# A change to a kernel

A Trainium2 kernel in raw Bass. Each change is traced through the code before it is run; then its result is given, and at the end why.

## The inputs

From the reference program:

~~~python
D_MODEL = 1024
BATCH = 1
SEQ = 256
DEPTH = 2
HEAD_DIM = 64
N_MIX_HEADS = D_MODEL // HEAD_DIM
CONV_WIDTH = D_MODEL // 4
CONV_GROUPS = CONV_WIDTH // HEAD_DIM
RET_HEADS = (N_MIX_HEADS - CONV_GROUPS) // 2
MOBA_HEADS = N_MIX_HEADS - CONV_GROUPS - RET_HEADS
RET_WIDTH = RET_HEADS * HEAD_DIM
MOBA_WIDTH = MOBA_HEADS * HEAD_DIM
IN_COLS = 4 * RET_WIDTH + 3 * MOBA_WIDTH + 3 * CONV_WIDTH
CONV_K = 3
RET_CHUNK = 128
MOBA_BLOCK = 256
MOBA_TOPK = 3
MOBA_Q_CHUNK = 16
REL_BUCKETS = 32
REL_MAX_DIST = 128
ROPE_BASE = 10000.0
D_FF = 256 * ((8 * D_MODEL // 3 + 255) // 256)
DN_ALPHA = (2.0 * DEPTH) ** 0.25
DN_BETA = (8.0 * DEPTH) ** -0.25
LN_EPS = 1e-5
F32 = jnp.float32
CTX_LEN = 256
GRID_W = 64
N_Q_HEADS = 8
N_KV_HEADS = 2
GQA_GROUP = N_Q_HEADS // N_KV_HEADS
Q_WIDTH = N_Q_HEADS * HEAD_DIM
KV_WIDTH = N_KV_HEADS * HEAD_DIM
CONV_WIDTH_2 = D_MODEL - Q_WIDTH
CONV_KERNEL = 31
IN_COLS_2 = Q_WIDTH + 2 * KV_WIDTH + 2 * CONV_WIDTH_2
Q_BLOCK = 128
def setup_inputs(seed=0):
    out = dict(first_inputs(seed))
    for name, value in second_inputs(seed + 1).items():
        if name != "x":
            out[name + "_2"] = value
    return out
def setup_inputs(seed=0):
    import zlib
    import numpy as np
    out = dict(_drawn_inputs(seed))
    spreads = {}
    factors = {'rel_bias': 3.522,
     'q_gain_2': 8.0,
     'k_gain_2': 8.0,
     'conv_b_2': 3.861,
     'ln_g_2': 4.602,
     'ln_b_2': 5.14,
     'beta_attn_2': 5.265,
     'beta_conv_2': 5.383,
     'final_g_2': 2.825}
    for name, (base, spread) in spreads.items():
        noise = np.random.default_rng([zlib.crc32(name.encode()), seed]).standard_normal(out[name].shape)
        drawn = base * np.exp(spread * noise) if base else spread * noise
        out[name] = __import__('jax').numpy.asarray(drawn.astype(out[name].dtype))
    for name, factor in factors.items():
        out[name] = (out[name] * factor).astype(out[name].dtype)
    return out
~~~

## The kernel

This version passes the check below. Parts that the changes do not touch are left out, as marked.

~~~python
from contextlib import ExitStack
import concourse.bass as bass
import numpy as np
from concourse import mybir
F32 = mybir.dt.float32
I32 = mybir.dt.int32
U32 = mybir.dt.uint32
ALU = mybir.AluOpType
ACT = mybir.ActivationFunctionType
AX = mybir.AxisListType.X
P = 128
D = 1024
S = 256
TT = S // P
DK = D // P
L = 2
HD = 64
# ... lines 18 to 27 left out
QW, KVW = QH * HD, KVH * HD
# ... lines 29 to 32 left out
EH, EK, TOPK = 8, 128, 16
# ... lines 34 to 54 left out
class Groups:
    def __init__(self):
        self.n, self.at = 0, {}
    def mark(self, *name):
        self.n += 1
        self.at[name] = self.n
        return 1
    def of(self, *name):
        return self.at[name]
class Banks:
    def __init__(self, pe, banks):
        self.pe, self.banks, self.i, self.read_out = pe, banks, 0, {}
    def take(self, sem, value):
        b = self.banks[self.i % len(self.banks)]
        self.i += 1
        self.hold(b, sem, value)
        return b
# ... lines 72 to 75 left out
        self.banks, self.i = [x for x in self.in_turn() if x != b], 0
    def put_back(self, b):
        self.banks, self.i = [b] + self.in_turn(), 0
# ... lines 79 to 96 left out
def program(nc, A, out):
    with ExitStack() as ctx:
# ... lines 99 to 117 left out
        groups_done = sem("groups_done")
# ... lines 119 to 145 left out
        act_out_ready = sem("act_out_ready")
        merged_ready = sem("merged_ready")
# ... lines 148 to 152 left out
        picksT_ready = sem("picksT_ready")
        keysT_ready = sem("keysT_ready")
        score_read = sem("score_read")
# ... lines 156 to 187 left out
        XT = sbuf("XT", [P, DK, S])
        CT = sbuf("CT", [P, DK, S])
        ROWS = sbuf("ROWS", [P, RING, D])
# ... lines 191 to 195 left out
        DOT = sbuf("DOT", [P, TT, PICKS])
        ONE = sbuf("ONE", [1, 32])
        SC = DOT[:].rearrange("p t n -> p (t n)").rearrange("p (k m) -> p k m", k=DK)
# ... lines 199 to 208 left out
        PS = ctx.enter_context(nc.psum_tensor("PS", [P, 8, 512], F32))
# ... lines 210 to 215 left out
        def wslot(s, k, n):
            return W[:, s, 0:k * n].rearrange("p (k n) -> p k n", k=k)
        def dve_chain(dve):
            count = Count()
            def link(ins):
                ins.then_inc(dve_step, 1)
                dve.wait_ge(dve_step, count.next())
            link.count = count
            return link
        def transposes(pe, banks, groups, name, src, n_k, sem_, base, width=P):
            for j in range(0, n_k, 2):
                b = banks.take(sem_, base + j // 2 + 1)
# ... lines 228 to 231 left out
                ins.then_inc(groups_done, groups.mark(name, j // 2))
                groups.at[name, j // 2, "bank"] = b
        def matmul_rows(pe, b, cols, lhs, rhs, n_k, start=True, stop=True):
            for k in range(n_k):
                ins = nc.tensor.matmul(PS[:, b, cols[0]:cols[1]], lhs(k), rhs(k),
                                       start=start and k == 0, stop=stop and k == n_k - 1)
            return ins
        def weights_in(pe, chunk, first=0):
            if first and chunk < WS:
                pe.wait_ge(first_loaded[chunk], 16 * first)
            else:
                pe.wait_ge(weights_loaded[chunk % WS], 16 * (chunk // WS + (0 if first else 1)))
        CHUNKS2 = [("w_in_2", 0, 512), ("w_in_2", 512, 256), ("w_in_2", 768, 512), ("w_in_2", 1280, 512),
                   ("w_o_2", 0, 512), ("w_o_2", 512, 512), ("peer_wq_2", 0, 512), ("peer_wq_2", 512, 512)]
        def first_load(sp, c, layer):
            if layer < L:
                name, n = "w_in", 512
                sp.dma_start(wslot(c, DK, n), wview(name, layer, c * 512, n)).then_inc(first_loaded[c], 16)
            else:
                name, o, n = CHUNKS2[c]
                sp.dma_start(wslot(c, DK, n), wview(name, 0, o, n)).then_inc(first_loaded[c], 16)
# ... lines 253 to 268 left out
        def mod_pe(pe, banks, groups, g, first):
            pe.wait_ge(mod_loaded[g % 2], 16 * ((g - first) // 2 + 1))
            pe.wait_ge(mod_bias_loaded, 16 * (g - first + 1))
# ... lines 272 to 281 left out
            ins.then_inc(groups_done, groups.mark("mod", g))
            groups.at["mod", g, "bank"] = b
        def mod_act(act, groups, g, first):
# ... lines 285 to 287 left out
            nc.scalar.copy(MODS[:, g % 2, :], PS[:, groups.at["mod", g, "bank"], 0:MODW]).then_inc(mod_read, 1)
            act.wait_ge(mod_read, g - first + 1)
# ... lines 290 to 297 left out
        with ExitStack() as ph:
# ... lines 299 to 305 left out
            with nc.Block() as block:
                groups = Groups()
                @block.tensor
                def _(pe):
# ... lines 310 to 318 left out
                    nc.tensor.matmul(PS[0:MOBA_H, b, 0:2 * S - 1], REL[:], BUCK[:], start=True,
                                     stop=True).then_inc(groups_done, groups.mark("rel"))
# ... lines 321 to 324 left out
                    for h in range(MOBA_H):
                        b = banks.take(score_read, h + 1)
                        nc.tensor.matmul(PS[:, b, 0:3 * P], flip, HANK[:, h, :], start=True,
                                         stop=True).then_inc(groups_done, groups.mark("bias", h))
                        groups.at["bias", h, "bank"] = b
                @block.sync
                def _(sp):
# ... lines 332 to 343 left out
                def _(act):
                    act.wait_ge(inputs_loaded, 4 * 16)
                    nc.scalar.activation(SCS[:], SCR[:], ACT.Silu).then_inc(silu_ready, 1)
                    act.wait_ge(groups_done, groups.of("rel"))
                    nc.scalar.copy(RELT[:], PS[0:MOBA_H, 1, 0:2 * S - 1]).then_inc(act_step, 1)
# ... lines 349 to 357 left out
                    for h in range(MOBA_H):
                        act.wait_ge(groups_done, groups.of("bias", h))
                        nc.scalar.copy(BIAS[:, h, :], PS[:, groups.at["bias", h, "bank"], 0:3 * P]).then_inc(score_read, 1)
                    act.wait_ge(score_read, MOBA_H)
# ... lines 362 to 365 left out
                def _(dve):
# ... lines 367 to 374 left out
                    nc.vector.tensor_copy(SC[:, :, 0:2], PS[:, 0, 0:16].rearrange("p (w k) -> p k w", w=2)).then_inc(cols_ready, 1)
            phase_end()
        def stream_buffers(ph, latent):
# ... lines 378 to 385 left out
            B["GAIN"] = sbuf("GAIN", [P, 2, HD], at=ph)
# ... lines 387 to 392 left out
            AR = ROWS[:].rearrange("p k d -> p (k d)")
            B["U"] = AR[:, 0:2048].rearrange("p (j s) -> p j s", j=8)
            B["PAD"] = AR[:, 2048:2048 + 4 * (S + 2 * HALO)].rearrange("p (j s) -> p j s", j=4)
            B["PR"] = AR[:, 4096:5120].rearrange("p (i n) -> p i n", i=2)
# ... lines 397 to 403 stand in the diff
            B["KPT"] = B["QR"][:].rearrange("p t n -> p (t n)")[:, 0:1024].rearrange("p (h k) -> p h k", h=EH)
            B["KEYS"] = B["PROJ"][:].rearrange("p t n -> p (t n)")[:, 0:1024]
            B["TV"] = sbuf("TV", [P, 2 * EH, TOPK], at=ph)
            B["TI"] = sbuf("TI", [P, 2 * EH, TOPK], U32, at=ph)
            B["TF"] = sbuf("TF", [P, 2 * EH, TOPK], at=ph)
            B["BV"] = sbuf("BV", [P, EH, TOPK], at=ph)
            B["BJ"] = sbuf("BJ", [P, EH, TOPK], U32, at=ph)
            B["J"] = sbuf("J", [P, 2, PICKS], U32, at=ph)
            B["JF"] = sbuf("JF", [P, 2, PICKS], at=ph)
            B["EI"] = sbuf("EI", [P, 2 + TT, PICKS], at=ph)
            B["SUM"] = sbuf("SUM", [P, 2, TT * QH], at=ph)
# ... lines 415 to 420 stand in the diff
            banks = Banks(pe, [0, 1, 2, 3, 4, 5])
            nk = 2 * S if latent else S
            pe.wait_ge(rows_loaded, 16 * 5)
            b = banks.take(cols_ready, 1)
            for j in range(CW2 // P):
                nc.tensor.transpose(PS[:, b, j * 34:j * 34 + 34], B["COLR"][:, j * P:(j + 1) * P], ident[0:34, 0:34])
            nc.tensor.transpose(PS[:, b, 136:152], B["MODR"][:], ident[0:16, 0:16]).then_inc(
                groups_done, groups.mark("cols"))
            pe.wait_ge(norm_ready, TT)
            transposes(pe, banks, groups, "xT", lambda t, k: CT_tok(B)[:, t, k * P:(k + 1) * P], DK, xT_ready, 0)
            pe.wait_ge(xT_ready, 4)
            for c, (o, n) in enumerate(((0, 512), (512, 256))):
                weights_in(pe, c, first)
                for t in range(TT):
                    b = banks.take(proj_ready, c * TT + t + 1)
                    matmul_rows(pe, b, (0, n), lambda k: XT[:, k, t * P:(t + 1) * P],
                                lambda k: wslot(c, DK, n)[:, k, :], DK).then_inc(
                        groups_done, groups.mark("proj", c, t))
                    groups.at["proj", c, t, "bank"] = b
            for j in range(8):
# ... lines 441 to 444 left out
                matmul_rows(pe, b, (0, S), lambda k: wslot(c, DK, 512)[:, k, (j % 4) * P:(j % 4 + 1) * P],
                            lambda k: XT[:, k, :], DK).then_inc(groups_done, groups.mark("u", j))
# ... lines 447 to 456 left out
            for i in range(n + 3):
                if i < n:
# ... lines 459 to 461 left out
                    nc.tensor.matmul(PS[:, b, 0:nk], B["QT"][q0:q0 + HD, h // 2, t * P:(t + 1) * P],
                                     B["KT"][q0:q0 + HD, h // (QH // KVH), 0:nk], start=True, stop=True
                                     ).then_inc(groups_done, groups.mark("score", i))
                    groups.at["score", i, "bank"] = b
                for k in range(3 * i, min(3 * i + 3, TAPS2)):
# ... lines 467 to 470 left out
                    if k == TAPS2 - 1:
                        ins.then_inc(groups_done, groups.mark("conv"))
                if beside and i in MOD_STEPS:
                    beside(banks, 1 + MOD_STEPS.index(i))
                if i == CONV_STEP:
                    pe.wait_ge(conv_ready, 2)
                    banks.put_back(5)
                    for t in range(TT):
# ... lines 479 to 481 left out
                        ins.then_inc(groups_done, groups.mark("convT", t))
                        groups.at["convT", t, "bank"] = b
                if 2 <= i < n + 2:
                    j = i - 2
                    pe.wait_ge(probs_ready, j + 1)
                    b = banks.take(probsT_ready, j + 1)
                    for kb in range(nb):
                        ins = nc.tensor.transpose(PS[:, b, kb * P:(kb + 1) * P], B["PR"][:, j % 2, kb * P:(kb + 1) * P], ident)
                    ins.then_inc(groups_done, groups.mark("pT", j))
                    groups.at["pT", j, "bank"] = b
                if i >= 3:
                    j = i - 3
                    t, h = divmod(j, QH)
                    pe.wait_ge(probsT_ready, j + 1)
                    kv = h // (QH // KVH)
                    for kb in range(nb):
                        ins = nc.tensor.matmul(PS[:, 6 + t, h * HD:(h + 1) * HD], B["PT"][:, j % 2, kb * P:(kb + 1) * P],
# ... lines 499 to 505 stand in the diff
                for c in range(2):
                    if t == 0:
                        weights_in(pe, 4 + c, first)
                    b = banks.take(y_read, t * 2 + c + 1)
                    matmul_rows(pe, b, (0, 512), lambda k: CT[:, 4 + k, t * P:(t + 1) * P],
                                lambda k: wslot(c, DK, 512)[:, 4 + k, :], 4).then_inc(groups_done, groups.mark("y", c, t))
                    groups.at["y", c, t, "bank"] = b
            pe.wait_ge(late_rows_loaded, 16 * 2)
            for g in range(2):
                b = banks.take(keysT_ready, g + 1)
                for h in range(4):
                    o = (g * 4 + h) * P
# ... lines 518 to 524 stand in the diff
                for c in range(2):
                    b = banks.take(mix_read, t * 2 + c + 1)
# ... lines 527 to 545 stand in the diff
                    b = banks.take(xT_ready, 4 + t * 2 + j + 1)
                    for k in range(4):
                        o = (4 * j + k) * P
                        ins = nc.tensor.transpose(PS[:, b, k * P:(k + 1) * P], H[:, t, o:o + P], ident)
# ... lines 550 to 567 stand in the diff
        def stream_sp(sp, groups, B, l, who, beside=None, first=0):
            m = mod_dram[l][who:who + 1]
            sp.dma_start(B["MODR"][:], m[:, 0:2 * D].rearrange("o (k p) -> (o k) p", p=P)).then_inc(rows_loaded, 16)
            sp.dma_start(B["COLR"][0:TAPS2, :], A["conv_w_2"][l]).then_inc(rows_loaded, 16)
            for i, name in enumerate(("conv_b_2", "beta_attn_2", "beta_conv_2")):
                sp.dma_start(B["COLR"][TAPS2 + i:TAPS2 + i + 1, :], A[name].rearrange("(o l) n -> l o n", o=1)[l]
                             ).then_inc(rows_loaded, 16)
            for c in range(0 if first else WS):
                name, o, n = CHUNKS2[c]
                sp.dma_start(wslot(c, DK, n), wview(name, l, o, n)).then_inc(weights_loaded[c], 16)
            for i, name in enumerate(("q_gain_2", "k_gain_2")):
                sp.dma_start(B["GAIN"][:, i, :], A[name].rearrange("(o l) n -> l o n", o=1)[l].to_broadcast([P, HD])
                             ).then_inc(inputs_loaded, 16)
            for i, name in enumerate(("ln_g_2", "ln_b_2")):
# ... lines 582 to 586 left out
            def late_chunk(c):
                name, o, n = CHUNKS2[c]
                sp.dma_start(wslot(c % WS, DK, n), wview(name, l, o, n)).then_inc(weights_loaded[c % WS], 16)
# ... lines 590 to 601 left out
        def root(act, n, i, scale, e):
            act.wait_ge(stat_ready, i + 1)
            nc.scalar.activation(rt[:, i % 2, 0:n], st[:, i % 2, 0:n], ACT.Sqrt, bias=eps[:, e:e + 1],
                                 scale=scale).then_inc(root_ready, 1)
        def stream_act(act, groups, B, l, latent, beside=None):
            nk = 2 * S if latent else S
            def bank(*name):
                act.wait_ge(groups_done, groups.of(*name))
                return groups.at[name + ("bank",)]
            root(act, TT, 0, 1.0 / D, 1)
            act.wait_ge(cols_ready, 1)
            for j in range(DK // 2):
                b = bank("xT", j)
                for k in range(2):
                    ins = nc.scalar.activation(XT[:, 2 * j + k, :], PS[:, b, k * S:(k + 1) * S], ACT.Identity,
                                               bias=B["MODC"][:, 2 * j + k:2 * j + k + 1],
                                               scale=B["MODC"][:, 8 + 2 * j + k:9 + 2 * j + k])
                ins.then_inc(xT_ready, 1)
            for c, (o, n) in enumerate(((0, 512), (512, 256))):
                for t in range(TT):
                    b = bank("proj", c, t)
                    nc.scalar.copy(B["PROJ"][:, t, o:o + n], PS[:, b, 0:n]).then_inc(proj_ready, 1)
# ... lines 624 to 631 left out
            for j in range(3):
# ... lines 633 to 636 left out
                else:
                    nc.scalar.copy(B["KT"][:, :, nk - S:nk], PS[:, b, :].rearrange("p (k s) -> p k s", k=KVH)
                                   ).then_inc(qkT_ready, 1)
            n = TT * QH
            def columns_in(name, k0, beta):
                for j in range(2):
                    b = bank(name, j)
                    for k in range(2 * j, 2 * j + 2):
                        ins = nc.scalar.activation(CT[:, k0 + k, :], PS[:, b, (k % 2) * S:(k % 2 + 1) * S], ACT.Copy,
                                                   scale=B["COLC"][:, k, beta:beta + 1])
                    ins.then_inc(catT_ready, 1)
            for i in range(n + 2):
                if beside and i - 1 in MOD_STEPS:
                    beside(1 + MOD_STEPS.index(i - 1))
                if i == CONV_STEP - 1:
                    act.wait_ge(groups_done, groups.of("conv"))
# ... lines 653 to 661 stand in the diff
                        act.wait_ge(groups_done, groups.of("pT", i - 2))
                    nc.scalar.activation(B["PR"][:, i % 2, 0:nk], PS[:, groups.at["score", i, "bank"], 0:nk], ACT.Exp,
                                         bias=B["NMAX"][:, i:i + 1], accum_out=B["SUM"][:, 0, i:i + 1]
                                         ).then_inc(probs_ready, 1)
                if i >= 2:
# ... lines 667 to 670 left out
                    nc.scalar.copy(B["PT"][:, j % 2, 0:nk], PS[:, b, 0:nk]).then_inc(probsT_ready, 1)
# ... lines 672 to 674 left out
            for t in range(TT):
                for c in range(2):
                    b = bank("y", c, t)
                    nc.scalar.activation(H[:, t, c * 512:(c + 1) * 512], PS[:, b, :], ACT.Copy, scale=ri[:, 1, t:t + 1]).then_inc(y_read, 1)
            for g in range(2):
                b = bank("keys", g)
                nc.scalar.copy(B["KPT"][:, 4 * g:4 * g + 4, :].rearrange("p h k -> p (h k)"), PS[:, b, :]
# ... lines 682 to 685 left out
            for t in range(TT):
                for j in range(2):
                    b = bank("hT", t, j)
                    nc.scalar.copy(XT[:, 4 * j:4 * j + 4, t * P:(t + 1) * P], PS[:, b, :].rearrange("p (k s) -> p k s", k=4)
# ... lines 690 to 703 stand in the diff
            b = (6, 2)[t]
            return PS[:, b:b + 2, :].rearrange("p n d -> p (n d)")
        def copy_h(t):
            nc.scalar.copy(h_of(t), H[:, t, :]).then_inc(h_copied, 1)
        def softmax_act(act, B, t, h0, h1, done):
            act.wait_ge(act_in_ready, 2 + done)
            e = B["EI"][:, 2 + t, h0 * TOPK:h1 * TOPK]
            nc.scalar.activation(e, e, ACT.Exp).then_inc(act_out_ready, 1)
        def diag(k):
            side = (CT if k < 16 else XT)[:].rearrange("p k s -> p (k s)")
            return side[:, (k % 16) * P:(k % 16 + 1) * P]
        def stream_pool(pool, groups, B):
            pool.wait_ge(cols_ready, 1)
            for k in range(TAPS2):
                if k in (0, 16):
                    pool.wait_ge(groups_done, groups.of(*{0: ("xT", DK // 2 - 1), 16: ("u", 7)}[k]))
                nc.gpsimd.tensor_scalar(diag(k), ident, B["COLC"][:, 3, k:k + 1], None, ALU.mult).then_inc(diag_ready, 1)
        def stream_dve(dve, link, groups, B, SRC, l, latent):
# ... lines 722 to 762 left out
            if latent:
                cos, sin = angles(C_COS2), angles(C_SIN2)
                for a, b in ((0, 8), (8, 10)):
# ... lines 766 to 771 left out
                    for half, (f1, f2, op) in enumerate(((cb, sb_, ALU.subtract), (sb_, cb, ALU.add))):
                        nc.vector.tensor_tensor(t1, q1, f1, ALU.mult)
                        link(nc.vector.tensor_tensor(t2, q2, f2, ALU.mult))
                        if a == 0:
                            dst = [B["QR"][:, :, 0:QW].rearrange("p t (h d) -> p t h d", h=n)[:, :, :, half * 32:half * 32 + 32]]
                        else:
                            dst = [kdst[:, :, :, c, half * 32:half * 32 + 32] for c in range(2)]
# ... lines 779 to 809 left out
            def conv_norm(step):
# ... lines 811 to 816 left out
                elif step == 1:
                    r = inverse(2, TT)
                    for t in range(TT):
                        nc.vector.tensor_scalar(B["Y"][:, t, :], PS[:, groups.at["convT", t, "bank"], :], B["BN"][:, t, 6:7], r[:, t:t + 1],
                                                ALU.subtract, ALU.mult).then_inc(conv_read, 1)
                else:
                    dve.wait_ge(conv_read, TT)
                    link(nc.vector.tensor_tensor(B["Y"], B["Y"], B["LNR"][:, 0:1, :].to_broadcast([P, TT, CW2]), ALU.mult))
                    nc.vector.tensor_tensor(B["Y"], B["Y"], B["LNR"][:, 1:2, :].to_broadcast([P, TT, CW2]), ALU.add).then_inc(act_in_ready, 1)
            for i in range(n):
                dve.wait_ge(groups_done, groups.of("score", i))
                nc.vector.tensor_reduce(B["NMAX"][:, i:i + 1], PS[:, groups.at["score", i, "bank"], 0:nk], AX, ALU.max,
                                        negate=True).then_inc(max_ready, 1)
                for k in range(3 * i, min(3 * i + 3, TAPS2)):
                    tap_step(k)
# ... lines 832 to 841 stand in the diff
            if not latent:
                dve.wait_ge(qkT_ready, 3)
                nc.vector.tensor_copy(KTC[:, 0], B["KT"][:, :, 0:S])
                nc.vector.tensor_copy(VC[:, 0], B["V"][:, 0:TT, :])
            dve.wait_ge(groups_done, groups.of("pv", n - 1))
            link(nc.vector.reciprocal(B["SUM"][:, 1, :], B["SUM"][:, 0, :]))
            for t in range(TT):
                ins = nc.vector.tensor_tensor(B["O"][:, t, :].rearrange("p (h d) -> p h d", h=QH),
# ... lines 850 to 856 stand in the diff
            for t in range(TT):
                dve.wait_ge(y_read, 2 * t + 2)
                for c in range(2):
                    dve.wait_ge(groups_done, groups.of("mix", c, t))
                    cols = slice(c * 512, (c + 1) * 512)
                    nc.vector.scalar_tensor_tensor(H[:, t, cols], PS[:, groups.at["mix", c, t, "bank"], :], o_scale[:, t:t + 1],
                                                   H[:, t, cols], ALU.mult, ALU.add).then_inc(mix_read, 1)
# ... lines 864 to 870 stand in the diff
            def best(vals, idx, src, these):
                for rnd in range(2):
                    o = slice(8 * rnd, 8 * rnd + 8)
# ... lines 874 to 878 left out
                    link(ins)
                    if rnd == 0:
                        for g in these:
# ... lines 882 to 888 stand in the diff
                n, heads, picks = h1 - h0, slice(h0, h1), slice(h0 * TOPK, h1 * TOPK)
                tv = B["TV"][:].rearrange("p (h c) k -> p h c k", c=2)[:, heads]
                tf = B["TF"][:].rearrange("p (h c) k -> p h c k", c=2)[:, heads]
                cand = B["CAND"].rearrange("p (h a b) -> p h a b", h=EH, a=TOPK)[:, heads]
                link(nc.vector.tensor_tensor(cand, tv[:, :, 0, :].rearrange("p h (k o) -> p h k o", o=1).to_broadcast([P, n, TOPK, TOPK]),
                                             tv[:, :, 1:2, :].to_broadcast([P, n, TOPK, TOPK]), ALU.add))
                best(B["BV"], B["BJ"], B["CAND"].rearrange("p (h n) -> p h n", h=EH), range(h0, h1))
# ... lines 896 to 899 left out
                hot = B["HOT"].rearrange("p (h a b) -> p h a b", h=EH, a=TOPK)[:, heads]
# ... lines 901 to 907 left out
                nc.vector.tensor_scalar(IDX[:, t, picks], B["EI"][:, 0, picks], BASE[:, 0:1], None, ALU.add).then_inc(picks_ready, 1)
# ... lines 909 to 911 left out
            def softmax_tail(t, h0, h1, done):
                n, picks = h1 - h0, slice(h0 * TOPK, h1 * TOPK)
                dve.wait_ge(act_out_ready, 2 + done)
# ... lines 915 to 920 left out
        with ExitStack() as ph:
            B = stream_buffers(ph, False)
            CX = sbuf("CX", [P, TT, D], at=ph)
            with nc.Block() as block:
                groups = Groups()
                @block.tensor
                def _(pe):
# ... lines 928 to 932 left out
                def _(sp):
                    sp.dma_start(CX[:], ctx_dram).then_inc(consts_loaded, 16)
                    def beside(late_chunk, gates):
# ... lines 936 to 947 left out
                        sp.wait_ge(groups_done, groups.of("mod", MOD_FIRST + 2))
                        late_chunk(4)
                        late_chunk(5)
# ... lines 951 to 957 stand in the diff
                        sp.wait_ge(groups_done, groups.of(*half_read.get(g, ("mod", g - 2))))
                        mod_load(sp, g)
                        sp.wait_ge(groups_done, groups.of("mod", g - 1))
# ... lines 961 to 971 left out
                def _(act):
# ... lines 973 to 978 left out
                def _(dve):
                    dve.wait_ge(consts_loaded, 16)
                    search_keys, search_pairs, softmax_tail, _, _ = stream_dve(dve, dve_chain(dve), groups, B, CX, 0, False)
# ... lines 982 to 987 left out
                def _(pool):
                    stream_pool(pool, groups, B)
            phase_end()
        with ExitStack() as ph:
# ... lines 992 to 1029 left out
            for l in range(L):
                with nc.Block() as block:
# ... lines 1032 to 1034 left out
                    def _(pe):
# ... lines 1036 to 1042 left out
                        for c, (o, n) in enumerate(PROJ_CH):
                            weights_in(pe, c, l + 1)
                            for t in range(TT):
                                b = banks.take(proj_ready, c * TT + t + 1)
                                matmul_rows(pe, b, (0, n), lambda k: XT[:, k, t * P:(t + 1) * P],
                                            lambda k: wslot(c % WS, DK, n)[:, k, :], DK).then_inc(
                                    groups_done, groups.mark("proj", c, t))
                                groups.at["proj", c, t, "bank"] = b
                        for j in range(6):
# ... lines 1052 to 1056 left out
                            matmul_rows(pe, b, (0, S), lambda k: wslot(c % WS, DK, n)[:, k, (j % 4) * P:(j % 4 + 1) * P],
                                        lambda k: XT[:, k, :], DK).then_inc(groups_done, groups.mark("u", j))
# ... lines 1059 to 1064 left out
                        for h in range(RET_H + 1):
                            if h < RET_H:
# ... lines 1067 to 1069 left out
                                nc.tensor.matmul(PS[:, b, S:3 * P], RT[q0:q0 + HD, 3 + pair, P:S], RT[q0:q0 + HD, pair, P:S], start=True, stop=True
                                                 ).then_inc(groups_done, groups.mark("rs", h))
                                groups.at["rs", h, "bank"] = b
                            if h >= 1:
# ... lines 1074 to 1080 left out
                                nc.tensor.matmul(PS[:, 5, cols], w[:, S:3 * P], v[1], start=False, stop=True
                                                 ).then_inc(groups_done, groups.mark("rpv", g))
                        for i in range(MOBA_H + 2):
                            if i < MOBA_H:
# ... lines 1085 to 1087 left out
                                nc.tensor.matmul(PS[:, b, P:3 * P], MT(pair)[q0:q0 + HD, P:S], MT(3 + pair)[q0:q0 + HD, :], start=True, stop=True
                                                 ).then_inc(groups_done, groups.mark("ms", i))
                                groups.at["ms", i, "bank"] = b
                            if 1 <= i <= MOBA_H:
# ... lines 1092 to 1096 left out
                                ins.then_inc(groups_done, groups.mark("pT", j))
                                groups.at["pT", j, "bank"] = b
                            if i >= 2:
# ... lines 1100 to 1108 left out
                                nc.tensor.matmul(PS[:, 5, cols], w[:, S:3 * P], v[1], start=False, stop=True
                                                 ).then_inc(groups_done, groups.mark("pv", j))
                        pe.wait_ge(merged_ready, 1)
                        transposes(pe, banks, groups, "yT", lambda t, k: YR[:, t, k * P:(k + 1) * P], 3, catT_ready, 0)
                        pe.wait_ge(merged_ready, 2)
# ... lines 1114 to 1116 left out
                        for t in range(TT):
                            for c in range(2):
# ... lines 1119 to 1121 left out
                                matmul_rows(pe, b, (0, 512), lambda k: CT[:, k, t * P:(t + 1) * P],
                                            lambda k: wslot(c, DK, 512)[:, k, :], DK).then_inc(
                                    groups_done, groups.mark("mix", c, t))
                                groups.at["mix", c, t, "bank"] = b
                        for t in range(TT):
                            pe.wait_ge(h_ready, t + 1)
                            for j in range(2):
# ... lines 1129 to 1132 left out
                                ins.then_inc(groups_done, groups.mark("x1T", t, j))
# ... lines 1134 to 1169 left out
                    def _(sp):
# ... lines 1171 to 1222 left out
                    def _(act):
                        def bank(*name):
                            act.wait_ge(groups_done, groups.of(*name))
                            return groups.at[name + ("bank",)]
# ... lines 1227 to 1279 left out
                    def _(dve):
# ... lines 1281 to 1351 left out
                        def scores(i):
                            dve.wait_ge(groups_done, groups.of("ms", i))
                            if i >= 2:
                                dve.wait_ge(groups_done, groups.of("pT", i - 2))
                            ins = nc.vector.scalar_tensor_tensor(PR[:, i % 2, :], PS[:, groups.at["ms", i, "bank"], 0:3 * P], HD ** -0.5,
                                                                 BIAS[:, i, :], ALU.mult, ALU.add)
                            ins.then_inc(act_in_ready, 1)
                            dve.wait_ge(act_in_ready, i + 1)
                            nc.vector.tensor_reduce(NM[:, 2 * i:2 * i + 1], PR[:, i % 2, 0:P], AX, ALU.max, negate=True)
                            nc.vector.tensor_reduce(NM[:, 2 * i + 1:2 * i + 2], PR[:, i % 2, P:3 * P], AX, ALU.max, negate=True
                                                    ).then_inc(max_ready, 1)
# ... lines 1363 to 1396 left out
                        for t in range(TT):
                            for c in range(2):
                                dve.wait_ge(groups_done, groups.of("mix", c, t))
                                cols = slice(c * 512, (c + 1) * 512)
                                nc.vector.scalar_tensor_tensor(X[:, t, cols], X[:, t, cols], ALPHA, PS[:, groups.at["mix", c, t, "bank"], :],
                                                               ALU.mult, ALU.add).then_inc(mix_read, 1)
# ... lines 1403 to 1439 left out
                    def _(pool):
# ... lines 1441 to 1448 left out
        AR = ROWS[:].rearrange("p k d -> p (k d)")
# ... lines 1450 to 1455 left out
        def keys_pe_cols(pe, banks, groups, B):
            pe.wait_ge(keys_loaded, 16 * 6)
            b = banks.take(cols_ready, 2)
            nc.tensor.transpose(PS[:, b, 0:16], B["MODR"][:], ident[0:16, 0:16]).then_inc(groups_done, groups.mark("kcols"))
# ... lines 1460 to 1463 left out
        def keys_pe_proj(pe, banks, groups):
            pe.wait_ge(xT_ready, 12)
            for t in range(TT):
                b = banks.take(proj_ready, 4 + t + 1)
                matmul_rows(pe, b, (0, 2 * KVW), lambda k: XT[:, k, t * P:(t + 1) * P], lambda k: KW[:, k, :], DK).then_inc(
# ... lines 1469 to 1473 left out
        def keys_sp(sp, B):
            sp.wait_ge(picks_ready, len(FOUND))
            for dst, src in ((KX, cx_dram.rearrange("p (t d) -> p t d", t=TT)), (KS, cs_dram.rearrange("t p d -> p t d")),
# ... lines 1477 to 1480 left out
                sp.dma_start(dst, src).then_inc(keys_loaded, 16)
# ... lines 1482 to 1489 left out
        def keys_act_proj(act, groups):
            for t in range(TT):
                act.wait_ge(groups_done, groups.of("kproj", t))
                nc.scalar.copy(KVS[:, t, :], PS[:, groups.at["kproj", t, "bank"], 0:2 * KVW]).then_inc(proj_ready, 1)
        def keys_act_turn(act, groups):
            act.wait_ge(groups_done, groups.of("kT", 0))
            nc.scalar.copy(KTC[:, 1], PS[:, groups.at["kT", 0, "bank"], :].rearrange("p (k s) -> p k s", k=KVH)).then_inc(qkT_ready, 1)
        def keys_dve(dve, link, groups, B, statistic, inverse, step):
# ... lines 1498 to 1507 left out
            elif step == 1:
# ... lines 1509 to 1514 left out
                nc.vector.tensor_scalar(B["MODC"][:, 8:16], PS[:, b, 8:16], 1.0, None, ALU.add).then_inc(cols_ready, 1)
# ... lines 1516 to 1535 left out
        at, vector_used, tensor_used = {}, {}, {}
# ... lines 1537 to 1547 left out
        with ExitStack() as ph:
            B = stream_buffers(ph, True)
            SCALE = sbuf("SCALE", [P, NSCALE, P], at=ph)
            for l in range(L):
                with nc.Block() as block:
                    groups = Groups()
                    @block.tensor
                    def _(pe):
# ... lines 1556 to 1583 left out
                    def _(sp):
                        stream_sp(sp, groups, B, l, 0, first=0 if l else L + 1)
                        sp.wait_ge(h_ready, TT)
                        sp.dma_start(B["ROW"][2], mod_dram[l][0:1, 5 * D:6 * D].to_broadcast([P, D])).then_inc(rows_loaded, 16)
                        if l == 0:
                            keys_sp(sp, B)
# ... lines 1590 to 1596 stand in the diff
                        softmax(0)
                        for g in range(TT * PICKS):
                            t, m = divmod(g, PICKS)
                            u = g // UNIT
                            if g % UNIT == 0:
# ... lines 1602 to 1604 left out
                                for k, (tk, h0, _) in enumerate(FOUND):
                                    if (tk * EH + h0) == u + 1:
# ... lines 1607 to 1623 left out
                            nc.scalar.activation(SCALE[:, i % NSCALE, :], ident, ACT.Copy, scale=COEF[:, t, m:m + 1]).then_inc(scale_ready, 1)
                    @block.vector
                    def _(dve):
# ... lines 1627 to 1654 left out
                        for v, g in ORDER:
# ... lines 1656 to 1659 left out
                            if v == 1:
                                if by_dve(g):
# ... lines 1662 to 1666 left out
                                    else:
                                        dve.wait_ge(rows_used, vector_used[v, g] - 1)
                                        nc.vector.scalar_tensor_tensor(ACC[:, t, :], row_slot(n), COEF[:, t, m:m + 1], ACC[:, t, :],
                                                                       ALU.mult, ALU.add).then_inc(rows_used, 1)
# ... lines 1671 to 1674 left out
                            nc.vector.tensor_tensor_reduce(row_slot(n), row_slot(n), h_of(t),
                                                           1.0, 0.0, ALU.mult, ALU.add, DOT[:, t, m:m + 1]).then_inc(rows_used, 1)
# ... lines 1677 to 1690 left out
                    def _(pool):
                        stream_pool(pool, groups, B)
                        for n, (v, g) in enumerate(ORDER):
# ... lines 1694 to 1697 left out
                            if n == RING2 // 2:
                                pool.wait_ge(groups_done, groups.of("pq", TT - 1, 0))
                            if n == RING2 * 3 // 4:
                                pool.wait_ge(groups_done, groups.of("pq", TT - 1, 1))
# ... lines 1702 to 1714 left out
        with ExitStack() as ph:
            FG = sbuf("FG", [P, D], at=ph)
            with nc.Block() as block:
                @block.sync
                def _(sp):
# ... lines 1720 to 1725 left out
                def _(act):
                    root(act, TT, 0, 1.0 / D, 1)
                @block.vector
                def _(dve):
# ... lines 1730 to 1806 left out
~~~

## The check

Each version is built for the chip and then run in the instruction-level simulator with its race detector on. The run must end, and the outputs must be finite and agree with the reference within bounds. A version can fail by a data race, a semaphore race, a deadlock, NaN or inf, wrong values, a read of memory that it has not written, or a refusal by the build. The simulator fills memory that was never written with NaN and refuses most reads of bytes that still belong to an earlier tile.

## Change 1, to the kernel above

~~~diff
--- before.py
+++ after.py
@@ -397,7 +397,6 @@
             B["PT"] = AR[:, 5120:6144].rearrange("p (i n) -> p i n", i=2)
             B["O"] = AR[:, 6144:7168].rearrange("p (t n) -> p t n", t=TT)
             B["Y"] = AR[:, 7168:8192].rearrange("p (t n) -> p t n", t=TT)
-            B["EY"] = AR[:, 1024:2048].rearrange("p (t n) -> p t n", t=TT)
             B["SC"] = [AR[:, 0:2048], AR[:, 2048:4096]]
             B["CAND"] = B["HOT"] = AR[:, 4096:6144]
             B["QPT"] = AR[:, 6144:8192].rearrange("p (t h s) -> p t h s", t=TT, h=EH)
@@ -415,6 +414,9 @@
             B["NMAX"] = sbuf("NMAX", [P, TT * QH], at=ph)
             B["BN"] = sbuf("BN", [P, TT, 8], at=ph)
             return B
+        HEADS = [[(0, 2), (2, 4), (4, 8)], [(0, 4), (4, 8)]]
+        def heads_up_to(t, h):
+            return sum(len(HEADS[i]) for i in range(t)) + sum(h0 < h for h0, _ in HEADS[t])
         CONV_STEP = 12
         MOD_STEPS = (4, 10)
         def stream_pe(pe, groups, B, latent, beside=None, first=0):
@@ -499,7 +501,7 @@
                                                B["V"][:, kb, kv * HD:(kv + 1) * HD], start=(kb == 0), stop=(kb == nb - 1))
                     ins.then_inc(groups_done, groups.mark("pv", j))
                 if i == n + 1:
-                    pe.wait_ge(merged_ready, 1)
+                    pe.wait_ge(act_out_ready, 1)
                     transposes(pe, banks, groups, "yT", lambda t, k: B["Y"][:, t, k * P:(k + 1) * P], 4, catT_ready, 0)
             pe.wait_ge(catT_ready, 2)
             for t in range(TT):
@@ -518,7 +520,7 @@
                     ins = nc.tensor.transpose(PS[:, b, h * P:(h + 1) * P], B["KEYS"][:, o:o + P], ident)
                 ins.then_inc(groups_done, groups.mark("keys", g))
                 groups.at["keys", g, "bank"] = b
-            pe.wait_ge(merged_ready, 2)
+            pe.wait_ge(merged_ready, 1)
             transposes(pe, banks, groups, "oT", lambda t, k: B["O"][:, t, k * P:(k + 1) * P], 4, catT_ready, 2)
             pe.wait_ge(catT_ready, 4)
             for t in range(TT):
@@ -527,19 +529,21 @@
                     matmul_rows(pe, b, (0, 512), lambda k: CT[:, k, t * P:(t + 1) * P],
                                 lambda k: wslot(c, DK, 512)[:, k, :], 4).then_inc(groups_done, groups.mark("mix", c, t))
                     groups.at["mix", c, t, "bank"] = b
-            def scores(t, half):
-                pe.wait_ge(picksT_ready, t * 2 + half + 1)
-                if t == 0 and half == 0:
+            def scores(t, u):
+                h0, h1 = HEADS[t][u]
+                pe.wait_ge(picksT_ready, heads_up_to(t, h1))
+                if t == 0 and u == 0:
                     pe.wait_ge(keysT_ready, 2)
-                bs = [banks.take(score_read, t * 4 + half * 2 + c + 1) for c in range(2)]
-                for i in range(4):
+                done = 2 * (heads_up_to(t, h1) - 1)
+                bs = [banks.take(score_read, done + c + 1) for c in range(2)]
+                for h in range(h0, h1):
+                    o = (h - h0) * P
                     for c in range(2):
-                        h = half * 4 + i
-                        ins = nc.tensor.matmul(PS[:, bs[c], i * P:(i + 1) * P], B["QPT"][c * HD:(c + 1) * HD, t, h, :],
+                        ins = nc.tensor.matmul(PS[:, bs[c], o:o + P], B["QPT"][c * HD:(c + 1) * HD, t, h, :],
                                                B["KPT"][c * HD:(c + 1) * HD, h, :], start=True, stop=True)
-                        if i == 3:
-                            ins.then_inc(groups_done, groups.mark("ps", t, half * 2 + c))
-                            groups.at["ps", t, half * 2 + c, "bank"] = bs[c]
+                        if h == h1 - 1:
+                            ins.then_inc(groups_done, groups.mark("ps", t, u, c))
+                            groups.at["ps", t, u, c, "bank"] = bs[c]
             for t in range(TT):
                 pe.wait_ge(h_ready, t + 1)
                 for j in range(2):
@@ -550,18 +554,19 @@
                     ins.then_inc(groups_done, groups.mark("hT", t, j))
                     groups.at["hT", t, j, "bank"] = b
                 pe.wait_ge(xT_ready, 4 + t * 2 + 2)
-                for j in range(2):
-                    if t == 0:
-                        weights_in(pe, 6 + j, first)
-                    b = banks.take(picksT_ready, t * 2 + j + 1)
-                    groups.at["pq", t, j, "bank"] = b
-                    for h in range(4):
-                        ins = matmul_rows(pe, b, (h * P, (h + 1) * P), lambda k: wslot(2 + j, DK, 512)[:, k, h * P:(h + 1) * P],
+                for u, (h0, h1) in enumerate(HEADS[t]):
+                    if t == 0 and h0 % 4 == 0:
+                        weights_in(pe, 6 + h0 // 4, first)
+                    b = banks.take(picksT_ready, heads_up_to(t, h1))
+                    groups.at["pq", t, u, "bank"] = b
+                    for h in range(h0, h1):
+                        j, i = divmod(h, 4)
+                        ins = matmul_rows(pe, b, ((h - h0) * P, (h - h0 + 1) * P), lambda k: wslot(2 + j, DK, 512)[:, k, i * P:(i + 1) * P],
                                           lambda k: XT[:, k, t * P:(t + 1) * P], DK)
-                        if j == 1 and h == 0:
-                            scores(t, 0)
-                    ins.then_inc(groups_done, groups.mark("pq", t, j))
-                scores(t, 1)
+                        if u and h == h0:
+                            scores(t, u - 1)
+                    ins.then_inc(groups_done, groups.mark("pq", t, u))
+                scores(t, len(HEADS[t]) - 1)
             return banks
         def CT_tok(B):
             return CT[:].rearrange("p k s -> p (k s)").rearrange("p (t d) -> p t d", t=TT)
@@ -653,9 +658,9 @@
                     nc.scalar.activation(B["U"][:, 3, :], PS[:, 5, 0:S], ACT.Identity, bias=B["COLC"][:, 3, TAPS2:TAPS2 + 1]).then_inc(conv_ready, 1)
                 if i == CONV_STEP + 1:
                     root(act, TT, 2, 1.0, 0)
-                if i == CONV_STEP + 3:
+                if i == n:
                     act.wait_ge(act_in_ready, 1)
-                    nc.scalar.activation(B["EY"], B["Y"], ACT.Exp, scale=-1.0).then_inc(act_out_ready, 1)
+                    nc.scalar.activation(B["Y"], B["Y"], ACT.Silu).then_inc(act_out_ready, 1)
                 if i < n:
                     act.wait_ge(max_ready, i + 1)
                     if i >= 2:
@@ -690,14 +695,14 @@
                                    ).then_inc(xT_ready, 1)
                 if t == 0:
                     root(act, 1, 6, 1.0 / D, 1)
-                for j in range(2):
-                    b = bank("pq", t, j)
-                    nc.scalar.copy(B["QPT"][:, t, 4 * j:4 * j + 4, :].rearrange("p h s -> p (h s)"), PS[:, b, :]
+                for u, (h0, h1) in enumerate(HEADS[t]):
+                    b = bank("pq", t, u)
+                    nc.scalar.copy(B["QPT"][:, t, h0:h1, :].rearrange("p h s -> p (h s)"), PS[:, b, 0:(h1 - h0) * P]
                                    ).then_inc(picksT_ready, 1)
                     for c in range(2):
-                        b = bank("ps", t, 2 * j + c)
-                        dst = B["SC"][t].rearrange("p (h c k) -> p h c k", c=2, k=EK)[:, j * 4:j * 4 + 4, c, :]
-                        nc.scalar.copy(dst, PS[:, b, :].rearrange("p (h k) -> p h k", h=4)).then_inc(score_read, 1)
+                        b = bank("ps", t, u, c)
+                        dst = B["SC"][t].rearrange("p (h c k) -> p h c k", c=2, k=EK)[:, h0:h1, c, :]
+                        nc.scalar.copy(dst, PS[:, b, 0:(h1 - h0) * P].rearrange("p (h k) -> p h k", h=h1 - h0)).then_inc(score_read, 1)
                 if latent and t == 0:
                     copy_h(0)
         def h_of(t):
@@ -832,10 +837,6 @@
                 if CONV_STEP <= i < CONV_STEP + 3:
                     conv_norm(i - CONV_STEP)
             dve.wait_ge(act_out_ready, 1)
-            link(nc.vector.tensor_scalar(B["EY"], B["EY"], 1.0, None, ALU.add))
-            link(nc.vector.reciprocal(B["EY"], B["EY"]))
-            nc.vector.tensor_tensor(B["Y"], B["Y"], B["EY"], ALU.mult).then_inc(merged_ready, 1)
-            dve.wait_ge(merged_ready, 1)
             statistic(sum_squares(lambda t: B["Y"][:, t, :], CW2))
             inverse(3, TT)
             dve.sem_inc(y_scale_ready, 1)
@@ -850,7 +851,7 @@
                                               PS[:, 6 + t, :].rearrange("p (h d) -> p h d", h=QH),
                                               B["SUM"][:, 1, t * QH:(t + 1) * QH].rearrange("p (h o) -> p h o", o=1).to_broadcast([P, QH, HD]), ALU.mult)
             ins.then_inc(merged_ready, 1)
-            dve.wait_ge(merged_ready, 2)
+            dve.wait_ge(merged_ready, 1)
             o_scale = inverse_root(TT, sum_squares(lambda t: B["O"][:, t, :], QW))
             dve.wait_ge(gates_loaded, 16 * 3)
             link(nc.vector.tensor_scalar(B["ROW"][2], B["ROW"][2], 1.0, None, ALU.add))
@@ -864,7 +865,7 @@
                 dve.wait_ge(mix_read, 2 * t + 2)
                 link(nc.vector.tensor_tensor(H[:, t, :], H[:, t, :], B["ROW"][0], ALU.mult))
                 nc.vector.tensor_tensor(SRC[:, t, :], SRC[:, t, :], H[:, t, :], ALU.add).then_inc(merged_ready, 1)
-                dve.wait_ge(merged_ready, 3 + t)
+                dve.wait_ge(merged_ready, 2 + t)
                 r = inverse_root(1, sum_squares(lambda _: SRC[:, t, :], D, 1))
                 link(nc.vector.scalar_tensor_tensor(H[:, t, :], SRC[:, t, :], r[:, 0:1], B["ROW"][2], ALU.mult, ALU.mult))
                 nc.vector.tensor_tensor(H[:, t, :], H[:, t, :], B["ROW"][1], ALU.add).then_inc(h_ready, 1)
@@ -882,7 +883,7 @@
                             ins = nc.vector.match_replace(src[:, g, :], vals[:, g, o], src[:, g, :], LOW)
                         link(ins)
             def search_keys(t, h0, h1):
-                dve.wait_ge(score_read, 4 * t + 2 * ((h1 + 3) // 4))
+                dve.wait_ge(score_read, 2 * heads_up_to(t, h1))
                 best(B["TV"], B["TI"], B["SC"][t].rearrange("p (g k) -> p g k", k=EK), range(2 * h0, 2 * h1))
                 link(nc.vector.tensor_copy(B["TF"][:, 2 * h0:2 * h1, :], B["TI"][:, 2 * h0:2 * h1, :]))
             def search_pairs(t, h0, h1):
@@ -951,7 +952,7 @@
                         mod_stored_to(sp, MOD_FIRST + 2)
                         gates()
                     stream_sp(sp, groups, B, 0, 1, beside)
-                    sp.wait_ge(merged_ready, 4)
+                    sp.wait_ge(merged_ready, 1 + TT)
                     sp.dma_start(cx_dram, CX[:].rearrange("p t d -> p (t d)")).then_inc(stored, 16)
                     for g in range(MOD_FIRST + 3, L * MODS_N):
                         half_read = {MOD_FIRST + 3: ("pq", TT - 1, 1), MOD_FIRST + 4: ("mix", 1, TT - 1)}
@@ -1590,7 +1591,7 @@
                     @block.scalar
                     def _(act):
                         stream_act(act, groups, B, l, True)
-                        act.wait_ge(score_read, 4 * TT)
+                        act.wait_ge(score_read, 2 * heads_up_to(TT - 1, EH))
                         copy_h(1)
                         def softmax(u):
                             softmax_act(act, B, *FOUND[u], u)
~~~

### Trace

1. Hunks in order.
 - `B["EY"]` (AR 1024:2048) goes away.
 - `HEADS` and `heads_up_to` are new.
 - The PE wait before "yT" becomes `act_out_ready` 1; the one before "oT" becomes `merged_ready` 1.
 - `scores(t, u)` and the "pq" loop run over chunks, with new counts for `picksT_ready` and `score_read` and keys ("ps", t, u, c).
 - ACT: the `Exp` into EY at i=15 becomes an in-place `Silu` on Y at i=n; QPT and SC copies go by chunk.
 - DVE: three EY instructions and one wait go; `merged_ready` waits drop by one; `search_keys` has a new wait.
 - SP waits `merged_ready` 1+TT. ACT waits `2 * heads_up_to(TT - 1, EH)` before `copy_h(1)`.

2. EY removal. The writers and readers of EY were the ACT `Exp`, the DVE add, reciprocal and multiply; all are removed. The deleted `merged_ready` increment sat on that multiply. Y still has its owner under the same name at AR 7168:8192.

3. Silu operand and value. Y times 1/(1+exp(-Y)) is silu(Y), so the function is unchanged. `ACT.Silu` is already used for SCS. Input and output are the same fp32 SBUF bytes with one identical pattern, which ScalarE may read and write.

4. Who orders Y? `conv_norm(2)` runs on DVE at i=14, and its last add increments `act_in_ready`. ACT at i=16 waits for 1, runs Silu and increments `act_out_ready`. DVE waits for 1 before `sum_squares`; PE waits for 1 before the yT transposes. Both readers therefore wait on completion of the Silu.

5. Could the move deadlock? n = 16. PE at i=17 issues pT 15, then pv 14, then waits `act_out_ready`. ACT at i=16 needs only `act_in_ready`, then copies PT for j=14, whose pT 14 PE issued at i=16. DVE reaches `conv_norm(2)` from convT, which PE issues at i=12. DVE's loop to i=15 needs score 15, issued at PE i=15. ACT's i=17 needs pT 15, issued ahead of PE's wait. No cycle appears.

6. Which waits left with the DVE block? Two links and one merged wait drained the earlier DVE instructions. The Trainium skill's VectorE page warns that a DRAIN does not make a same-engine read-after-write safe. The last DVE instructions before are the Y add and the max reductions through i=15. ACT waited `max_ready` 16 at its i=15, before Silu at i=16, and `act_in_ready` 1 as well. `act_out_ready` 1 therefore implies that they all completed, so `statistic` starts behind finished work.

7. `merged_ready` counts. O gives 1, the SRC add gives 2 at t=0 and 3 at t=1. DVE waits 1, then 2+t = 2 and 3. PE waits 1 before oT, and the O write is the only thing that gives it. SP waits 1+2 = 3 before storing CX, which is the last SRC add. All increments come from DVE, each waited by DVE before the next. Any further wait in left-out lines cannot be judged.

8. `heads_up_to`: (0,2)=1, (0,4)=2, (0,8)=3, (1,4)=4, (1,8)=5. ACT increments `picksT_ready` once per chunk, total 5, and `score_read` twice, total 10. In `scores(0,0)`: wait picksT 1, done=0, banks release at score_read 1 and 2. In `scores(0,2)`: wait 3, done=4, release 5 and 6. In `scores(1,1)`: wait 5, done=8, release 9 and 10. These match ACT's order: QPT copy, c=0, c=1.

9. PE order at t=0. pq(0,0) computes heads 0,1 and marks. For u=1, head 2 is computed, `scores(0,0)` runs, then head 3; `ins` is head 3's last matmul. Marks fall in issue order: ps(0,0,0), ps(0,0,1), pq(0,1). The TensorE page says matmuls complete in program order, so cumulative `groups_done` is sound. ACT reads pq00, ps000, ps001, pq01 in that same order.

10. Banks, six in rotation. Takes numbered from hT(0,0): a0, a1 hT; a2 pq00; a3 pq01; a4, a5 ps00; a6 pq02; a7, a8 ps01; a9, a10 ps02; a11, a12 hT1. a8 reuses a2, released by picksT 1. a9 reuses a3, released by picksT 2. a10 reuses a4, released by score_read 1. a12 reuses a6, released by picksT 3, which `scores(0,2)` already awaited. From a6 on, every release is an ACT read preceding anything PE still owes it. No bank cycle, and a pq bank differs from its two score banks.

11. Accumulation. Each head's eight-step group closes before another `start=True` in its bank. Clearing bits leaves finished data, per the PSUM page. c=0 and c=1 use different row halves but different banks. Two-head chunks write columns 0:256, and ACT reads exactly 0:256.

12. Weights. Chunk 6 is awaited at h0=0, chunk 7 at h0=4 (`6 + 4 // 4`). `divmod(h, 4)` gives heads 2,3 slot 2 columns 256:512, and heads 4..7 slot 3 columns from 0. The middle chunk needs only slot 2, already awaited. The lambdas are evaluated immediately.

13. Slot reuse. Pool waits pq(TT-1,0), still heads 0..3 of the last tile, and pq(TT-1,1), heads 4..7; SP's `half_read` uses the latter. Tile 1 keeps two chunks, so these names still mean the last reads of slots 2 and 3.

14. `search_keys`. For tile 0 with h1=1 or 2 the wait is 2; h1=3 or 4 gives 4; above 4 gives 6. For tile 1, 8 or 10. Each covers the chunk holding head h1-1. Heads occupy contiguous 256-element strips of SC, so DVE's `match_replace` on heads 0:2 touches 0:512 while ACT writes from 512. CAND overlays PR and PT, whose use ended before the pv n-1 wait.

15. `copy_h(1)` writes banks 2 and 3 after score_read 10, the final score read; earlier pq and hT reads are ACT's own, and PE wrote before them. The later PE work shown depends on `scale_ready`, which ACT raises afterwards.

16. Weighing. The riskiest new access is DVE's and PE's read of Y written by ACT in place; `act_out_ready` 1 closes it. The count rewrite balances at every printed consumer. Remaining risk is a forgotten count in left-out lines. The forecast is a pass.

Verdict before the run: it passes the check (chance of passing: 85 in 100).

### Result

The version passed the check. It also gave the right result on a Trainium2 chip.

## Why change 1 passed

A near version failed with a data race:

~~~text
PsumBankConflict: PSUM bank conflict (core 0): Activation READ(PS) and the earlier PE WRITE(PS) both use PSUM bank 0, partitions 0-31, and nothing orders them: the earlier instruction is PE instruction #524 and engine Activation is only synchronized with PE instructions through #516.
Prior Instruction I-850 :  PE Matmult out=[dt.float32@PS_set+256:[[4096, 128], [1, 128]]] in=[dt.float32@XT_set+1792:[[2048, 128], [1, 128]], dt.float32@W_set+12032:[[16384, 128], [1, 128]]] start_tensor_calc=False stop_tensor_calc=True tile_size=(128, 128) tile_position=(0, 0) 
[cut]
~~~

From that version to this one:

~~~diff
--- before.py
+++ after.py
@@ -555,18 +555,16 @@
                     groups.at["hT", t, j, "bank"] = b
                 pe.wait_ge(xT_ready, 4 + t * 2 + 2)
-                for h in range(EH):
-                    j, i = divmod(h, 4)
-                    if i == 0:
-                        if t == 0:
-                            weights_in(pe, 6 + j, first)
-                        b = banks.take(picksT_ready, heads_up_to(t, 4 * j + 4))
-                    ins = matmul_rows(pe, b, (i * P, (i + 1) * P), lambda k: wslot(2 + j, DK, 512)[:, k, i * P:(i + 1) * P],
-                                      lambda k: XT[:, k, t * P:(t + 1) * P], DK)
-                    for u, (h0, h1) in enumerate(HEADS[t]):
-                        if h == h1 - 1:
-                            ins.then_inc(groups_done, groups.mark("pq", t, u))
-                            groups.at["pq", t, u, "bank"] = b
-                        if h == h1:
-                            scores(t, u)
+                for u, (h0, h1) in enumerate(HEADS[t]):
+                    if t == 0 and h0 % 4 == 0:
+                        weights_in(pe, 6 + h0 // 4, first)
+                    b = banks.take(picksT_ready, heads_up_to(t, h1))
+                    groups.at["pq", t, u, "bank"] = b
+                    for h in range(h0, h1):
+                        j, i = divmod(h, 4)
+                        ins = matmul_rows(pe, b, ((h - h0) * P, (h - h0 + 1) * P), lambda k: wslot(2 + j, DK, 512)[:, k, i * P:(i + 1) * P],
+                                          lambda k: XT[:, k, t * P:(t + 1) * P], DK)
+                        if u and h == h0:
+                            scores(t, u - 1)
+                    ins.then_inc(groups_done, groups.mark("pq", t, u))
                 scores(t, len(HEADS[t]) - 1)
             return banks
@@ -700,6 +698,5 @@
                 for u, (h0, h1) in enumerate(HEADS[t]):
                     b = bank("pq", t, u)
-                    o = h0 % 4 * P
-                    nc.scalar.copy(B["QPT"][:, t, h0:h1, :].rearrange("p h s -> p (h s)"), PS[:, b, o:o + (h1 - h0) * P]
+                    nc.scalar.copy(B["QPT"][:, t, h0:h1, :].rearrange("p h s -> p (h s)"), PS[:, b, 0:(h1 - h0) * P]
                                    ).then_inc(picksT_ready, 1)
                     for c in range(2):
~~~

The place most likely to break is the new hand-over of heads 0 and 1 while the PE goes on with heads 2 and 3. Here `b = banks.take(picksT_ready, heads_up_to(t, h1))` stands inside `for u, (h0, h1) in enumerate(HEADS[t])`, so each chunk has its own bank. ACT may copy chunk (0, 0) to QPT while the PE writes head 2, because head 2 lies in another bank. The columns then start at `(h - h0) * P`, and ACT reads `0:(h1 - h0) * P`.

The near version took a bank only at `if i == 0`, once per four heads, yet marked "pq" after head 1. The message fits: output offset 256 is column 256 of bank 0, and weight offset 12032 = 2*4096 + 7*512 + 256 is the last step of head 2 from slot 2. ACT is synchronized through #516, eight matmuls before #524, which is likely the end of head 1. The ACT read is likely the QPT copy of chunk (0, 0). Columns 0:256 and 256:384 do not overlap, but the rule concerns the bank: the message and the Trainium skill's PSUM page both forbid two unordered engines on one bank and quadrant.

The Silu is also closed: ACT waits `act_in_ready` 1, and both readers of Y wait `act_out_ready` 1.

The trace in hindsight. The forecast was right. Steps 9 and 10 decided it: marks in issue order, and take a2 for pq(0,0) against a3 for pq(0,1). Step 11 adds that ACT reads exactly the columns the chunk wrote. The trace never asked what the PE writes while ACT copies heads 0 and 1, and step 16 named Y as the riskiest access instead, so the bank risk was closed by its facts without being posed.

Step 15 rests on left-out PE lines for the work after `copy_h(1)`, and step 7 left possible waits in left-out lines open. The pass settles both for this build in the simulator, and the chip gave the right result.

To carry over. When a PSUM group is split so that a reader starts on the first part earlier, check that the parts still being written lie in another bank; disjoint columns of one bank do not separate two engines.
